# A change to a kernel

A Trainium2 kernel in raw Bass. Each change is traced through the code before it is run; then its result is given, and at the end why.

## The inputs

From the reference program:

~~~python
D_MODEL = 1024
BATCH = 1
SEQ = 256
DEPTH = 1
N_MIXERS = 2
N_ATTN_LAYERS = (DEPTH + N_MIXERS - 1) // N_MIXERS
N_FOURIER_LAYERS = DEPTH // N_MIXERS
N_DIFF_HEADS = 8
DIFF_HEAD_DIM = D_MODEL // N_DIFF_HEADS // 2
DIFF_V_DIM = 2 * DIFF_HEAD_DIM
Q_BLOCK = 128
N_FOURIER_GROUPS = 4
FOURIER_GROUP_DIM = D_MODEL // N_FOURIER_GROUPS
N_EXPERT_GROUPS = 4
EXPERTS_PER_GROUP = 4
N_EXPERTS = N_EXPERT_GROUPS * EXPERTS_PER_GROUP
EXPERT_TOP_K = 2
D_EXPERT = D_MODEL // 2
N_ADA = 6
ADA_INIT_SCALE = 0.5
EPS = 1e-6
N_ATTN_HEADS = 8
ATTN_HEAD_DIM = 64
KV_LATENT = 256
N_IDX_HEADS = 8
IDX_HEAD_DIM = 32
TOPK_MAX = 256
N_RWKV_HEADS = 8
RWKV_HEAD_DIM = 64
DECAY_LORA = 64
AAA_LORA = 64
GATE_LORA = 160
N_GROUPS = 4
EXPERTS_PER_GROUP_2 = 8
N_EXPERTS_2 = N_GROUPS * EXPERTS_PER_GROUP_2
D_EXPERT_2 = 512
TOP_K_EXPERTS = 2
NORM_EPS = 1e-6
GN_EPS = 64e-5
ATTN_W = N_ATTN_HEADS * ATTN_HEAD_DIM
RWKV_W = N_RWKV_HEADS * RWKV_HEAD_DIM
IDX_Q_W = N_IDX_HEADS * IDX_HEAD_DIM
def setup_inputs(seed=0):
    out = dict(first_inputs(seed))
    for name, value in second_inputs(seed + 1).items():
        if name != "x":
            out[name + "_2"] = value
    return out
def setup_inputs(seed=0):
    import zlib
    import numpy as np
    out = dict(_drawn_inputs(seed))
    spreads = {}
    factors = {'norm_mix': 6.666,
     'norm_ffn': 4.158,
     'attn_lam_q1': 3.155,
     'attn_lam_k1': 102.712,
     'attn_lam_q2': 6.639,
     'attn_lam_k2': 8.0,
     'attn_subln': 4.716,
     'router_group_b': 8.0,
     'router_expert_b': 7.964,
     'mix_norm_g_2': 4.313,
     'kv_norm_g_2': 28.621,
     'q_norm_g_2': 30.375,
     'k_norm_g_2': 32.938,
     'rwkv_w2_2': 5.41,
     'rwkv_a0_2': 7.459,
     'rwkv_k_k_2': 200.0,
     'rwkv_k_a_2': 8.0,
     'rwkv_ln_w_2': 200.0,
     'rwkv_ln_b_2': 197.439,
     'moe_norm_g_2': 14.388,
     'router_expert_bias_2': 32.474,
     'rwkv_w0_2': 2.686}
    for name, (base, spread) in spreads.items():
        noise = np.random.default_rng([zlib.crc32(name.encode()), seed]).standard_normal(out[name].shape)
        drawn = base * np.exp(spread * noise) if base else spread * noise
        out[name] = __import__('jax').numpy.asarray(drawn.astype(out[name].dtype))
    for name, factor in factors.items():
        out[name] = (out[name] * factor).astype(out[name].dtype)
    return out
~~~

## The kernel

This version passes the check below. Parts that the changes do not touch are left out, as marked.

~~~python
import math
from contextlib import ExitStack
import numpy as np
import concourse.bass as bass
from concourse import mybir
F32 = mybir.dt.float32
I32 = mybir.dt.int32
ALU = mybir.AluOpType
ACT = mybir.ActivationFunctionType
X = mybir.AxisListType.X
P = 128
S = 256
D = 1024
NT = S // P
KC = D // P
EPS = 1e-6
CELL = 4096
# ... lines 18 to 27 left out
    at, out = 0, {}
# ... lines 29 to 32 left out
def build(nc, inp, out, debug=None, until=99):
    ctx = ExitStack()
    with ctx:
# ... lines 36 to 38 left out
        def sem(name):
            if name not in sems:
                sems[name] = nc.alloc_semaphore(name)
            return sems[name]
# ... lines 43 to 62 left out
        side = sb("side", 2 * CELL)
        acc = sb("acc", 6 * D)
# ... lines 65 to 69 left out
        ident = sb("ident", P)
        ones = sb("ones", P)
        before = sb("before", P)
# ... lines 73 to 89 left out
        ps = [ctx.enter_context(nc.psum_tensor(f"ps{i}", [P, 512], F32)) for i in range(8)]
# ... lines 91 to 198 left out
        def gate_out2(act, i, bank):
            act.wait_ge(sem("g2_psum"), i + 1)
            act.activation(g_b[:, i // 2, i % 2 * 512:(i % 2 + 1) * 512], bank[:, :], ACT.Copy).then_inc(sem("g2_out"), 1)
# ... lines 202 to 238 left out
        def rms_scalar(act, n, scr, ready, apart=False):
            def square(t):
                act.wait_ge(sem(ready[0]), ready[1 + t])
                act.activation(scr[:, t * D:(t + 1) * D], x3[:, t, :], ACT.Square,
                               accum_out=small[:, 8 + t:9 + t]).then_inc(sem("ssq"), 1)
# ... lines 244 to 288 left out
        def hT_scalar(act, n):
            act.wait_ge(sem("modc_ready"), (1, 2, 3, 4)[n])
            for c in HT_SCALAR:
                act.wait_ge(sem("hT_psum"), 4 * n + c // 2 + 1)
                dst, src, scale, shift = hT_args(n, c)
                act.activation(dst, src, ACT.Identity, scale=scale, bias=shift).then_inc(sem("hT_done_a"), 1)
# ... lines 295 to 327 left out
        def router_scalar(act, k):
            act.wait_ge(sem("part_psum"), k + 1)
            act.activation(part_logits, ps[0][:, 0:S], ACT.Copy).then_inc(sem("part_out"), 1)
# ... lines 331 to 377 left out
        def start_pool(pool):
            p_step(pool.memset(ident[:, :], 0.0))
            pool.affine_select(out=ident[:, :], in_=ident[:, :], compare_op=ALU.not_equal, fill=1.0, base=0,
                               pattern=[[-1, P]], channel_multiplier=1).then_inc(sem("ident"), 1)
# ... lines 382 to 392 left out
        def start_tensor(pe):
            pe.wait_ge(sem("ident"), 1)
            pe.wait_ge(sem("c_loaded"), 32)
            pe.transpose(ps[2][:, 0:16], rowsC, ident[0:16, 0:16]).then_inc(sem("c_psum"), 1)
# ... lines 397 to 404 left out
            pe.transpose(ps[0][:, 0:P], rowsA, ident[:, :]).then_inc(sem("colsA_psum"), 1)
# ... lines 406 to 411 left out
        def start_scalar(act):
# ... lines 413 to 416 left out
            act.activation(rows_0, ps[1][:, :], ACT.Copy).then_inc(sem("rows_0"), 1)
# ... lines 418 to 424 left out
        H = 8
# ... lines 426 to 468 left out
        if True:
# ... lines 470 to 492 left out
            def attention_tensor(pe):
# ... lines 494 to 516 left out
                def scores(u):
                    h, t = u // NT, u % NT
                    if t == 0:
                        pe.wait_ge(sem("qk_out"), h + 1)
                    if u >= 2:
                        pe.wait_ge(sem("att_biased"), u - 1)
                    for w in range(2):
                        last = pe.matmul(ps[2 * (u % 2) + w][:, 0:S], qkT[w * 64:(w + 1) * 64, 0, h, t * P:(t + 1) * P],
                                         qkT[w * 64:(w + 1) * 64, 1, h, :], start=True, stop=True)
                    last.then_inc(sem("att_scores"), 1)
                def turn(u):
                    pe.wait_ge(sem("att_a"), u + 1)
                    if u:
                        pe.wait_ge(sem("att_aT"), u)
                    for k in range(2):
                        last = pe.transpose(ps[4][:, k * P:(k + 1) * P], sS[:, u % 3, k * P:(k + 1) * P], ident[:, :])
                    last.then_inc(sem("att_aT_psum"), 1)
                def av(u):
                    h = u // NT
                    pe.wait_ge(sem("att_aT"), u + 1)
                    pe.wait_ge(sem("v_out"), h + 1)
                    if u:
                        pe.wait_ge(sem("att_o"), u)
                    for k in range(2):
                        last = pe.matmul(ps[5][:, 0:P], aT[:, u % 2, k * P:(k + 1) * P],
                                         v3[:, k, h * P:(h + 1) * P], start=(k == 0), stop=(k == 1))
                    last.then_inc(sem("att_av"), 1)
                hT_wait(pe, 0)
                def rows_b():
                    pe.wait_ge(sem("rowsB_loaded"), 16 * N_ROWS_B)
                    pe.transpose(ps[5][:, 0:P], rowsB, ident[:, :]).then_inc(sem("colsB_psum"), 1)
# ... lines 548 to 586 left out
            def attention_scalar(act):
                hT_scalar(act, 0)
                def exponentials(u):
                    act.wait_ge(sem("att_max"), u + 1)
                    for w in range(2):
                        x = sS[:, u % 3, w * S:(w + 1) * S]
                        act.activation(x, x, ACT.Exp, bias=st_a[:, 4 * u + w:4 * u + w + 1], scale=0.125,
                                       accum_out=st_a[:, 4 * u + 2 + w:4 * u + 3 + w]).then_inc(sem("att_exp"), 1)
                def take_turned(u):
                    act.wait_ge(sem("att_aT_psum"), u + 1)
                    act.activation(aT[:, u % 2, :], ps[4][:, 0:S], ACT.Copy).then_inc(sem("att_aT"), 1)
                def square(u):
# ... lines 599 to 602 left out
                    act.activation(unused[:, :], o3[:, t, h * P:(h + 1) * P], ACT.Square,
                                   accum_out=st_a[:, 128 + t * H + h:129 + t * H + h]).then_inc(sem("o_sq"), 1)
                for h in range(H + 1):
                    a, b = 2 * h - 2, 2 * h - 1
                    if h == 1:
                        act.wait_ge(sem("lam_sums"), 1)
                        act.activation(lam[:, 2:4], lam[:, 0:2], ACT.Exp).then_inc(sem("lam_exp"), 1)
# ... lines 610 to 619 left out
                    if h < H:
                        act.wait_ge(sem("qk_psum"), h + 1)
                        act.activation(qkT[:, :, h, :], ps[6][:, :].rearrange("p (w s) -> p w s", w=2), ACT.Copy).then_inc(
# ... lines 623 to 626 left out
                    if h < H:
                        act.wait_ge(sem("v_psum"), h + 1)
                        act.activation(v3[:, :, h * P:(h + 1) * P], ps[7][:, 0:S].rearrange("p (t d) -> p t d", t=NT),
                                       ACT.Copy).then_inc(sem("v_out"), 1)
# ... lines 631 to 779 left out
        def output_scalar(act):
            for step in OT_STEPS:
                if step[0] in OT_SCALAR:
                    act.wait_ge(sem("oT_psum"), OT_STEPS.index(step) + 1)
                    for c in step:
                        act.activation(oT[:, c, :], ps[4 + c // 2][:, (c % 2) * S:(c % 2 + 1) * S], ACT.Copy, scale=sub08).then_inc(
# ... lines 786 to 846 left out
        def route(k, ne, has_bg):
            EP = ne // NG
            NR = NG + ne
            W_TAB = ROUNDS * ne + 2
            bias = tmp[:, 2560:2560 + NR]
# ... lines 852 to 873 left out
            if True:
                def route_pool(pool):
                    pool.iota(prio, pattern=[[-1, 8]], base=8, channel_multiplier=0,
                              allow_small_or_imprecise_dtypes=True).then_inc(sem("prio"), 1)
                    pool.memset(acc[:, 0:2 * D], 0.0).then_inc(sem("ada2_cleared"), 1)
# ... lines 879 to 886 left out
                def route_scalar(act):
                    act.wait_ge(sem("g_shifted"), k + 1)
                    act.activation(gs, gs, ACT.Exp).then_inc(sem("g_exp"), 1)
                    act.wait_ge(sem("d12"), k + 1)
                    act.activation(d12, d12, ACT.Exp).then_inc(sem("d12_exp"), 1)
# ... lines 892 to 958 left out
        def experts_quads(afterwards):
# ... lines 960 to 1089 left out
            def quads_scalar(act):
                def take(half, count):
                    act.wait_ge(sem("q_gat_psum"), count)
                    for c in range(4 * half, 4 * half + 4):
                        last = act.activation(xg[:, c, :], (gate_ps, up_ps)[half][:, (c % 4) * P:(c % 4 + 1) * P],
                                              ACT.Identity, scale=modc[:, 2 * KC + c:2 * KC + c + 1],
                                              bias=modc[:, 3 * KC + c:3 * KC + c + 1])
# ... lines 1097 to 1105 left out
                for h in range(2):
                    act.wait_ge(sem("q_y_done"), 2 * h + 2)
                    act.activation(x3[:, 1, h * 512:(h + 1) * 512], y_ps[2 + h][:, :], ACT.Copy).then_inc(sem("x_last1"), 1)
# ... lines 1109 to 1132 left out
        def route_quads():
            k, ne, has_bg = 1, NE_MAX, False
            EP = ne // NG
            NR = NG + ne
            bias = tmp[:, 2560:2560 + NR]
# ... lines 1138 to 1157 left out
            if True:
# ... lines 1159 to 1175 left out
                def route_scalar(act):
                    act.wait_ge(sem("g_shifted"), k + 1)
                    act.activation(gs, gs, ACT.Exp).then_inc(sem("g_exp"), 1)
                    act.wait_ge(sem("d12"), k + 1)
                    act.activation(d12, d12, ACT.Exp).then_inc(sem("d12_exp"), 1)
# ... lines 1181 to 1241 left out
        def experts(k, ne, sides, afterwards):
# ... lines 1243 to 1259 left out
            def flat(e, j, par):
                if odd(e, j, par):
                    return side[:, SPARE[e] * CELL:(SPARE[e] + 1) * CELL]
                return ring[:, (3 * e + j) * CELL:(3 * e + j + 1) * CELL]
            def dst(e, j, par):
                if odd(e, j, par):
                    return side[:, SPARE[e] * CELL:(SPARE[e] + 1) * CELL].rearrange("p (c n) -> p c n", c=KC)
# ... lines 1267 to 1310 left out
            def pairs_tensor(pe):
# ... lines 1312 to 1337 left out
                def own_rows():
                    pe.wait_ge(sem("rounds" + n), 1)
                    for t in range(NT):
                        for h in range(2):
                            pe.matmul(y_ps[2 * t + h][:, :], ident[:, :], x3[:, t, h * 512:(h + 1) * 512],
# ... lines 1343 to 1349 left out
                def pair(i, par):
# ... lines 1351 to 1362 left out
                    for t in range(NT):
                        last = pe.transpose(out_ps[1][:, t * P:(t + 1) * P], ohw[:, t, :], ident[:, :])
# ... lines 1365 to 1369 left out
                    for f in range(FC):
                        last = pe.transpose(out_ps[0][:, f * P:(f + 1) * P], hid.rearrange("p (q f) -> p f q", f=FC)[:, f, :], ident[:, :])
# ... lines 1372 to 1392 left out
            def pairs_scalar(act):
                def take(half, count):
                    act.wait_ge(sem("gat_psum" + n), count)
                    for c in range(4 * half, 4 * half + 4):
                        last = act.activation(xg[:, c, :], (gate_ps, up_ps)[half][:, (c % 4) * P:(c % 4 + 1) * P],
                                              ACT.Identity, scale=modc[:, 2 * KC + c:2 * KC + c + 1],
                                              bias=modc[:, 3 * KC + c:3 * KC + c + 1])
# ... lines 1400 to 1409 left out
                for h in range(2):
                    act.wait_ge(sem("y_done" + n), 2 * h + 2)
                    act.activation(x3[:, 1, h * 512:(h + 1) * 512], y_ps[2 + h][:, :], ACT.Copy).then_inc(sem("x_new" + n), 1)
            def pairs_vector(v):
# ... lines 1414 to 1422 left out
                def body(it, side):
# ... lines 1424 to 1434 left out
                    if side is not None:
                        side(v, it)
# ... lines 1437 to 1454 left out
        def ada2_side(eng, it):
            ws, a = acc[:, 2 * D:4 * D], acc[:, 0:2 * D]
# ... lines 1457 to 1507 left out
            debug(nc, sem, locals())
            return
        give_back()
        COUNTED = {
            "pj_psum": ("pj_q", "pj_q", "pj_kv", "pj_qi", "pj_ki"),
# ... lines 1513 to 1520 stand in the diff
        }
        def at(event, n=1):
            for names in COUNTED.values():
                if event in names:
                    return [i + 1 for i, x in enumerate(names) if x == event][n - 1]
            raise KeyError(event)
        w_in = inp["w_in_2"][0]
        sq6 = acc[:, 0:1024]
        st6 = acc[:, 3584:3840]
# ... lines 1530 to 1539 left out
        LATE_SHIFT = 11
        def shifted_product(pe, m, halves=(0, 1)):
            i = 2 + m // 4 if m < 12 else 5
            o = (m % 4) * P if m < 12 else (m - 12) * P
            n = 32 if m == 14 else P
            if o == 0 and 0 in halves:
                p2_ready(pe, i)
            before_ = [x for x in range(m) if SHIFT_BANKS[x] == SHIFT_BANKS[m]]
            if before_:
                pe.wait_ge(sem("mixed_done"), before_[-1] + 1)
            for c in range(4 * halves[0], 4 * halves[-1] + 4):
                last = pe.matmul(ps[SHIFT_BANKS[m]][0:n, 0:S], p2(i)[:, c, o:o + n], hT[:, c, :], start=(c == 0), stop=(c == KC - 1))
            if 1 in halves:
                last.then_inc(sem("pj_shift"), 1)
        def shifted_own(act, m):
            n = 32 if m == 14 else P
            act.wait_ge(sem("pj_shift"), m + 1)
            act.activation(mixed[0:n, m, :], ps[SHIFT_BANKS[m]][0:n, 0:S], ACT.Copy, scale=omm[0:n, m:m + 1]).then_inc(
                sem("mixed_own"), 1)
        def shifted_before(v, m):
            n = 32 if m == 14 else P
            v.wait_ge(sem("mixed_own"), m + 1)
            a = mixed[0:n, m, 1:S]
            v.scalar_tensor_tensor(a, ps[SHIFT_BANKS[m]][0:n, 0:S - 1], colsB[0:n, MU0 + m:MU0 + m + 1], a,
                                   ALU.mult, ALU.add).then_inc(sem("mixed_done"), 1)
# ... lines 1565 to 1576 left out
        def add_head(v, u):
# ... lines 1578 to 1586 left out
            if h == 7:
                v.tensor_copy(st6[:, 200 + t:201 + t], work[:, t, 0:1]).then_inc(sem("idx_score"), 1)
# ... lines 1589 to 1597 left out
        def head_norm(v, sq, st, act_sem, who, a):
            v.wait_ge(sem(act_sem), at(who + "_sq"))
            v_step(v.tensor_reduce(st6[:, st:st + 16], sq.rearrange("p (g d) -> p g d", d=64), X, ALU.add))
            v.tensor_scalar(st6[:, st:st + 16], st6[:, st:st + 16], 1.0 / 64, EPS, ALU.mult, ALU.add).then_inc(sem("norm_vec"), 1)
            v.wait_ge(sem(act_sem), at(who + "_root"))
            v_step(v.reciprocal(st6[:, st:st + 16], st6[:, st + 16:st + 32]))
            g = a.rearrange("p (g d) -> p g d", d=64)
            v.tensor_tensor(g, g, st6[:, st:st + 16].unsqueeze(2).broadcast_to((P, 16, 64)), ALU.mult).then_inc(sem("norm_vec"), 1)
# ... lines 1606 to 1620 left out
        if True:
# ... lines 1622 to 1670 left out
            def project_tensor(pe):
# ... lines 1672 to 1705 left out
                for m in range(4):
                    for u in range(4 * m, 4 * m + 4):
                        dots(pe, u)
                    shifted_product(pe, m)
                for m in range(4, SHIFT_NOW):
                    shifted_product(pe, m)
            def project_scalar(act):
# ... lines 1713 to 1715 left out
                for t in range(NT):
                    act.wait_ge(sem("pj_psum"), at("pj_q", t + 1))
                    act.activation(q_tok[:, t, :], ps[t][:, :], ACT.Copy).then_inc(sem("pj_out"), 1)
                act.wait_ge(sem("pj_psum"), at("pj_kv", 1))
                act.activation(tmp[:, 1024:1536], ps[2][:, :], ACT.Copy).then_inc(sem("pj_out"), 1)
                act.wait_ge(sem("pj_out"), at("pj_q_out", 2))
                act.activation(acc[:, 4096:5120], tmp[:, 0:1024], ACT.Square).then_inc(sem("pj_out"), 1)
                act.wait_ge(sem("pj_out"), at("pj_kv_out", 1))
                for t in range(NT):
                    act.activation(sq6[:, t * S:(t + 1) * S], kvl[:, t, :], ACT.Square,
                                   accum_out=st6[:, t:t + 1]).then_inc(sem("pj_out"), 1)
                act.wait_ge(sem("norm_vec"), at("lat_ms", 1))
                act.activation(st6[:, 4:6], st6[:, 2:4], ACT.Sqrt).then_inc(sem("pj_out"), 1)
                act.wait_ge(sem("norm_vec"), at("q_ms", 1))
                act.activation(st6[:, 32:48], st6[:, 16:32], ACT.Sqrt).then_inc(sem("pj_out"), 1)
                act.wait_ge(sem("pj_psum"), at("pj_qi", 1))
                act.activation(tmp[:, 1536:2048], ps[3][:, :], ACT.Copy).then_inc(sem("pj_out"), 1)
                act.wait_ge(sem("pj_psum"), at("pj_ki", 1))
                act.activation(kiT, ps[4][:, 0:S], ACT.Copy).then_inc(sem("pj_out"), 1)
                act.activation(w_idx, ps[4][:, S:S + 16], ACT.Copy, scale=1.0 / 16.0).then_inc(sem("pj_out"), 1)
                act.wait_ge(sem("omm"), 1)
                act.wait_ge(sem("mixed_zero"), 1)
                for m in range(4):
                    for u in range(4 * m, 4 * m + 4):
                        relu(act, u)
                    shifted_own(act, m)
                for m in range(4, SHIFT_NOW):
                    shifted_own(act, m)
            def project_vector(v):
# ... lines 1745 to 1758 left out
                v.tensor_scalar(st6[:, 2:4], st6[:, 0:2], 1.0 / S, EPS, ALU.mult, ALU.add).then_inc(sem("norm_vec"), 1)
                v.wait_ge(sem("pj_out"), at("lat_root", 1))
                v_step(v.reciprocal(st6[:, 6:8], st6[:, 4:6]))
                v.tensor_tensor(kvl, kvl, st6[:, 6:8].unsqueeze(2).broadcast_to((P, NT, S)), ALU.mult).then_inc(sem("norm_vec"), 1)
                head_norm(v, acc[:, 4096:5120], 16, "pj_out", "q", tmp[:, 0:1024])
                for k in range(4, ADA2_CHUNKS):
# ... lines 1765 to 1768 left out
                    shifted_before(v, k - 4)
        k_tok = side[:, 0:1024].rearrange("p (t d) -> p t d", t=NT)
        vv_tok = side[:, 1024:2048].rearrange("p (t d) -> p t d", t=NT)
        qT2 = side[:, 2048:3072].rearrange("p (c s) -> p c s", c=4)
        kT2 = side[:, 3072:4096].rearrange("p (c s) -> p c s", c=4)
        latT = side[:, 4096:4608].rearrange("p (c s) -> p c s", c=2)
# ... lines 1775 to 1787 stand in the diff
        TOPK = 64
        def load_gates(sp, i):
            p2_load(sp, GATE0 + i, p2(GATE0 + i), w_cols(w_in, GA0 + i * 512, GA0 + (i + 1) * 512))
        gates_sb = p2(GATE0).rearrange("p (k t) (w n) -> p w k t n", t=NT, w=4)
        if True:
# ... lines 1793 to 1812 left out
            def sparse_tensor(pe):
                pe.wait_ge(sem("idx_relu"), 16)
                pe.wait_ge(sem("norm_vec"), at("lat_normed", 1))
                for c in range(2):
                    for t in range(NT):
                        last = pe.transpose(ps[2][:, c * S + t * P:c * S + (t + 1) * P], kvl[:, t, c * P:(c + 1) * P], ident[:, :])
                last.then_inc(sem("turn_psum"), 1)
                pe.wait_ge(sem("norm_vec"), at("q_normed", 1))
                for c in range(4):
                    for t in range(NT):
                        last = pe.transpose(ps[c // 2][:, (c % 2) * S + t * P:(c % 2) * S + (t + 1) * P],
                                            q_tok[:, t, c * P:(c + 1) * P], ident[:, :])
                last.then_inc(sem("turn_psum"), 1)
                shifted_product(pe, SHIFT_NOW)
                pe.wait_ge(sem("kv_up_loaded"), 16)
                pe.wait_ge(sem("turn_out"), at("latT_done", 2))
# ... lines 1829 to 1836 left out
                shifted_product(pe, SHIFT_NOW + 1)
                pe.wait_ge(sem("norm_vec"), at("k_normed", 1))
                pe.wait_ge(sem("turn_out"), at("qT_done", 4))
                for c in range(4):
                    for t in range(NT):
                        last = pe.transpose(ps[c // 2][:, (c % 2) * S + t * P:(c % 2) * S + (t + 1) * P],
                                            k_tok[:, t, c * P:(c + 1) * P], ident[:, :])
                last.then_inc(sem("turn_psum"), 1)
                def scores(u):
                    h, t = unit(u)
                    jo = (h % 2) * 64
                    if u == 0:
                        pe.wait_ge(sem("turn_out"), at("kT_done", 4))
                        pe.wait_ge(sem("kv_out"), 4)
                    if u >= 4:
                        pe.wait_ge(sem("sa_biased"), u - 3)
# ... lines 1853 to 1901 stand in the diff
                act.wait_ge(sem("ada2_cols_summed"), ADA2_CHUNKS)
                for i in range(4):
                    n, t = i // 2, i % 2
                    act.wait_ge(sem("kv_psum"), i + 1)
                    act.activation((k_tok, vv_tok)[n][:, t, :], ps[3 - t][:, :], ACT.Copy).then_inc(sem("kv_out"), 1)
                    if i == 1:
                        act.wait_ge(sem("kv_out"), 2)
                        act.activation(sq6, side[:, 0:1024], ACT.Square).then_inc(sem("k_act"), 1)
                act.wait_ge(sem("norm_vec"), at("k_ms", 1))
# ... lines 1911 to 1932 stand in the diff
                    v.wait_ge(sem("turn_psum"), at("lat_psum", 1))
                    for c in range(2):
                        v.tensor_scalar(latT[:, c, :], ps[2][:, c * S:(c + 1) * S], colB("kv_norm_g_2", c), None, ALU.mult).then_inc(
                            sem("turn_out"), 1)
                def turn_q():
                    v.wait_ge(sem("turn_psum"), at("q_psum", 1))
                    for c in range(4):
                        v.tensor_scalar(qT2[:, c, :], ps[c // 2][:, (c % 2) * S:(c % 2 + 1) * S], qk_cols[:, 1:2], None,
                                        ALU.mult).then_inc(sem("turn_out"), 1)
                def turn_k():
                    v.wait_ge(sem("turn_psum"), at("k_psum", 1))
                    for c in range(4):
                        v.tensor_scalar(kT2[:, c, :], ps[c // 2][:, (c % 2) * S:(c % 2 + 1) * S], colsB[:, nB + 1:nB + 2], None,
                                        ALU.mult).then_inc(sem("turn_out"), 1)
# ... lines 1947 to 1949 left out
                for r in range(TOPK // 8):
                    for t in range(NT):
                        if r == 0:
                            v.wait_ge(sem("idx_causal"), t + 1)
                        top = st6[:, 160 + 8 * t:168 + 8 * t]
                        v_step(v.max(top, work[:, t, :]))
                        v_step(v.match_replace(work[:, t, :], top, work[:, t, :], TAKEN))
                    for x in BESIDE.get(r, ()):
                        if x == "k":
                            head_norm(v, sq6, 48, "k_act", "k", side[:, 0:1024])
                        elif isinstance(x, int):
                            shifted_before(v, x)
# ... lines 1962 to 1966 left out
                shifted_before(v, 9)
                def first(u):
                    h, t = unit(u)
                    b = lg[:, u % 3, :]
                    v.wait_ge(sem("sa_scores"), u + 1)
                    if u >= 3:
                        v.wait_ge(sem("sa_exp"), u - 2)
                    v.scalar_tensor_tensor(b, dst2[:, t, :], -2.0 ** -(h + 1), ps[u % 4][:, 0:S], ALU.mult, ALU.add).then_inc(
                        sem("sa_biased"), 1)
                    v.wait_ge(sem("sa_biased"), u + 1)
# ... lines 1977 to 2002 stand in the diff
        c5 = 5 * CELL
        def ch4(a):
            return a.rearrange("p (c s) -> p c s", c=4)
        aa, LL, kk, gg = [ring[:, c5 + i * 1024:c5 + (i + 1) * 1024] for i in range(4)]
        eP, ePrev, eN, bonus, t1, t2_ = [acc[:, i * 1024:(i + 1) * 1024] for i in range(6)]
        tl = tmp[:, :].rearrange("p (w c s) -> p w c s", w=4, c=4)
        rT_, aT_, kT_, bT_ = [tmp[:, i * 1024:(i + 1) * 1024] for i in range(4)]
        toks = side[:, 0:4096].rearrange("p (w t d) -> p w t d", w=4, t=NT)
        v_tk, k_tk, b_tk, a_tk = [toks[:, i, :, :] for i in range(4)]
        tw = side[:, 4096:4352]
        sgl = side[:, 4352:4864].rearrange("p (c s) -> p c s", c=2)
# ... lines 2014 to 2017 left out
        if True:
# ... lines 2019 to 2022 left out
            def prepare_tensor(pe):
# ... lines 2024 to 2026 left out
                    last = pe.matmul(ps[c // 2][:, (c % 2) * S:(c % 2 + 1) * S], lora[0:64, c * P:(c + 1) * P], tw[0:64, :],
                                     start=True, stop=True)
                last.then_inc(sem("prep_psum"), 1)
                for c in range(4):
                    last = pe.matmul(ps[2 + c // 2][:, (c % 2) * S:(c % 2 + 1) * S], lora[64:128, c * P:(c + 1) * P],
# ... lines 2032 to 2038 stand in the diff
                                         lora[:, 512 * (k + 1) + c * P:512 * (k + 1) + (c + 1) * P], sgl[:, k, :],
                                         start=(k == 0), stop=(k == 1))
                last.then_inc(sem("prep_psum"), 1)
                pe.wait_ge(sem("prep_vec"), at("kk_sq", 1))
                for n in range(2):
# ... lines 2044 to 2046 left out
                def turn(w, src, banks, name):
                    for c in range(4):
                        for t in range(NT):
                            last = pe.transpose(ps[banks + t][:, c * P:(c + 1) * P], ch4(src)[:, c, t * P:(t + 1) * P], ident[:, :])
                    last.then_inc(sem("prep_psum"), 1)
                turn(0, ring[:, 4 * CELL + 2048:4 * CELL + 3072], 0, "v")
# ... lines 2053 to 2068 left out
                turn(1, kT_, 2, "k")
                pe.wait_ge(sem("prep_vec"), at("tilde", 2))
                pe.wait_ge(sem("prep_act"), at("gate_out", 1))
                turn(2, bT_, 4, "b")
                pe.wait_ge(sem("prep_vec"), at("tilde", 3))
                pe.wait_ge(sem("prep_act"), at("tok_out", 1))
# ... lines 2075 to 2081 stand in the diff
                for c in range(4):
                    act.activation(ch4(ePrev)[:, c, :], ps[c // 2][:, (c % 2) * S:(c % 2 + 1) * S], ACT.Sigmoid,
                                   bias=colB("rwkv_w0_2", c)).then_inc(sem("prep_act"), 1)
                act.wait_ge(sem("prep_psum"), at("a_psum", 1))
                for c in range(4):
                    act.activation(ch4(aa)[:, c, :], ps[2 + c // 2][:, (c % 2) * S:(c % 2 + 1) * S], ACT.Sigmoid,
                                   bias=colB("rwkv_a0_2", c)).then_inc(sem("prep_act"), 1)
                act.wait_ge(sem("prep_psum"), at("gate_psum", 1))
                for n in range(2):
                    last = act.activation(gg[:, n * 512:(n + 1) * 512], ps[4 + n][:, :], ACT.Copy)
# ... lines 2092 to 2097 left out
                def tok(w, banks):
                    act.wait_ge(sem("prep_psum"), at("tok_psum", w + 1))
                    for t in range(NT):
                        last = act.activation(toks[:, w, t, :], ps[banks + t][:, :], ACT.Copy)
# ... lines 2102 to 2104 left out
                act.activation(eP, LL, ACT.Exp).then_inc(sem("prep_act"), 1)
                act.activation(eN, LL, ACT.Exp, scale=-1.0).then_inc(sem("prep_act"), 1)
                act.wait_ge(sem("prep_vec"), at("logprev", 1))
                act.activation(ePrev, ePrev, ACT.Exp).then_inc(sem("prep_act"), 1)
# ... lines 2109 to 2157 left out
        Gs = acc[:, 0:1024].rearrange("p (t h d) -> p t h d", t=NT, h=8)
        Yv = acc[:, 1024:2048].rearrange("p (t h d) -> p t h d", t=NT, h=8)
        y_tok = acc[:, 2048:3072].rearrange("p (t h d) -> p t h d", t=NT, h=8)
        MT = side[:, 4096:6144].rearrange("p (q c d) -> p q c d", q=4, c=NC)
        NN = ring[:, c5:c5 + 2048].rearrange("p (q c d) -> p q c d", q=4, c=NC)
        SS = side[:, 2048:4096].rearrange("p (q c d) -> p q c d", q=4, c=NC)
        W2 = [acc[:, 4096 + i * 1024:4096 + (i + 1) * 1024] for i in range(2)]
        exp_v = [side[:, 6144 + i * 512:6144 + (i + 1) * 512] for i in range(2)]
# ... lines 2166 to 2170 left out
        if True:
# ... lines 2172 to 2201 left out
            def recur_tensor(pe):
# ... lines 2203 to 2227 left out
                def steps(u):
# ... lines 2229 to 2266 left out
                    def turned():
                        pe.wait_ge(sem("i_gh"), 2 * u + 1)
                        pe.matmul(ps[B][js, 0:P], mat(b, UH)[:, 64:P], ident[:, :], start=True, stop=True).then_inc(sem("i_sol"), 1)
# ... lines 2270 to 2293 left out
            def recur_scalar(act):
                def steps(u):
                    h, t, js, q, b = inst(u)
                    B = 4 * b
                    def sq(n, dst):
                        def f():
                            act.wait_ge(sem(f"i_sq{b}"), 3 * (u // 2) + n)
                            k = 2 if n < 3 else 1
                            act.activation(mat(b, dst, k), ps[B + 2][:, 0:k * P], ACT.Copy).then_inc(sem(f"i_q{b}"), 1)
                        return f
                    def uh():
                        act.wait_ge(sem(f"i_u{b}"), u // 2 + 1)
                        act.activation(mat(b, UH)[:, 0:64], ps[B + 3][:, 0:64], ACT.Copy)
                        act.activation(Yv[:, t, h, :], ps[B + 3][:, 64:P], ACT.Copy).then_inc(sem(f"i_ud{b}"), 1)
                    def off():
                        act.wait_ge(sem(f"i_w{b}"), u // 2 + 1)
                        act.activation(mat(b, QA), ps[B + 2][:, 0:P], ACT.Copy).then_inc(sem(f"i_off{b}"), 1)
                    def turned():
                        act.wait_ge(sem("i_sol"), 4 * (u // 2) + 3 + u % 2)
                        act.activation(HT[js, 2 * q + t, :], ps[B][js, 0:P], ACT.Copy)
                    def nmap():
                        act.wait_ge(sem("i_maps"), u + 1)
                        act.wait_ge(sem("i_mdone"), u + 1)
                        act.activation(NN[js, q, 4 * t:4 * t + 4, :], ps[B + 2][js, S:2 * S].rearrange("p (c d) -> p c d", c=4),
                                       ACT.Copy).then_inc(sem("i_end"), 1)
                    return [sq(1, QB), sq(2, QA), sq(3, QB), uh, off, turned, nmap]
                act.wait_ge(sem("prep_vec"), at("bonus_done", 1))
                for c in range(4):
                    act.activation(ch4(bonus)[:, c, :], ch4(bonus)[:, c, :], ACT.Identity, bias=colB("rwkv_ln_b_2", c))
# ... lines 2323 to 2333 left out
            def recur_vector(v):
                def steps(u):
                    h, t, js, q, b = inst(u)
                    B = 4 * b
                    def first():
# ... lines 2339 to 2341 left out
                        v.tensor_tensor(mat(b, PTA), mat(b, QTA), ident[:, :], ALU.add).then_inc(sem(f"i_q{b}"), 1)
# ... lines 2343 to 2364 left out
                    def maps():
                        v.wait_ge(sem("i_maps"), u + 1)
                        v.tensor_tensor(MT[js, q, 4 * t:4 * t + 4, :], ps[B + 2][js, 0:S].rearrange("p (c d) -> p c d", c=4),
                                        ident[js, js].unsqueeze(1).broadcast_to((64, 4, 64)), ALU.add).then_inc(sem("i_mdone"), 1)
# ... lines 2369 to 2711 left out
~~~

## The check

Each version is built for the chip and then run in the instruction-level simulator with its race detector on. The run must end, and the outputs must be finite and agree with the reference within bounds. A version can fail by a data race, a semaphore race, a deadlock, NaN or inf, wrong values, a read of memory that it has not written, or a refusal by the build. The simulator fills memory that was never written with NaN and refuses most reads of bytes that still belong to an earlier tile.

## Change 1, to the kernel above

~~~diff
--- before.py
+++ after.py
@@ -1513,8 +1513,8 @@
             "pj_out": ("pj_q_out", "pj_q_out", "pj_kv_out", "q_sq", "lat_sq", "lat_sq", "lat_root", "q_root", "pj_qi_out", "pj_ki_out", "pj_ki_out"),
             "norm_vec": ("lat_ms", "lat_normed", "q_ms", "q_normed", "k_ms", "k_normed"),
             "k_act": ("k_sq", "k_root"),
-            "turn_psum": ("lat_psum", "q_psum", "k_psum", "oa_psum"),
-            "turn_out": ("latT_done", "latT_done", "qT_done", "qT_done", "qT_done", "qT_done", "kT_done", "kT_done", "kT_done", "kT_done", "oa_out"),
+            "turn_psum": ("lat_psum", "q_psum", "k_psum"),
+            "turn_out": ("latT_done", "latT_done", "qT_done", "qT_done", "qT_done", "qT_done", "kT_done", "kT_done", "kT_done", "kT_done"),
             "prep_psum": ("w_psum", "a_psum", "gate_psum", "kk_psum", "tok_psum", "bonus_psum", "tok_psum", "tok_psum", "tok_psum"),
             "prep_act": ("tanh", "sgl", "wa_out", "wa_out", "wa_out", "wa_out", "wa_out", "wa_out", "wa_out", "wa_out", "gate_out", "kk_root", "tok_out", "eP", "eN", "ePrev", "tok_out", "tok_out", "tok_out"),
             "prep_vec": ("kk_sq", "logdecay", "logprev", "rk_done", "tilde", "tilde", "tilde", "r_tilde", "bonus_done"),
@@ -1775,13 +1775,12 @@
         work = acc[:, 5120:5632].rearrange("p (t s) -> p t s", t=NT)
         drop = side[:, 5120:5632].rearrange("p (t s) -> p t s", t=NT)
         dst2 = side[:, 5632:6144].rearrange("p (t s) -> p t s", t=NT)
-        o_tok = side[:, 6144:7168].rearrange("p (t d) -> p t d", t=NT)
         oaT = side[:, 7168:8192].rearrange("p (c s) -> p c s", c=4)
         RL = 8
         rl = acc[:, 1024:1024 + RL * S].rearrange("p (b s) -> p b s", b=RL)
         lg = acc[:, 0:768].rearrange("p (b s) -> p b s", b=3)
-        ee = acc[:, 2560:3072].rearrange("p (b s) -> p b s", b=2)
-        eT = acc[:, 3072:3584].rearrange("p (b s) -> p b s", b=2)
+        ee = acc[:, 1024:2048].rearrange("p (b s) -> p b s", b=4)
+        eT = acc[:, 2048:3072].rearrange("p (b s) -> p b s", b=4)
         def unit(u):
             return 2 * (u // 4) + u % 2, u // 2 % NT
         TAKEN = -3.3e38
@@ -1853,49 +1852,46 @@
                     pe.matmul(ps[u % 4][:, 0:S], qT2[jo:jo + 64, h // 2, t * P:(t + 1) * P], kT2[jo:jo + 64, h // 2, :],
                               start=True, stop=True).then_inc(sem("sa_scores"), 1)
                 def turn(u):
-                    pe.wait_ge(sem("sa_exp"), u + 1)
+                    pe.wait_ge(sem("sa_norm"), u + 1)
                     if u >= 2:
                         pe.wait_ge(sem("sa_eT"), u - 1)
                     if u == 0:
                         pe.wait_ge(sem("kv_out"), 4)
                     for k in range(2):
-                        last = pe.transpose(ps[4 + u % 2][:, k * P:(k + 1) * P], ee[:, u % 2, k * P:(k + 1) * P], ident[:, :])
+                        last = pe.transpose(ps[4 + u % 2][:, k * P:(k + 1) * P], ee[:, u % 4, k * P:(k + 1) * P], ident[:, :])
                     last.then_inc(sem("sa_eT_psum"), 1)
-                def av(u):
-                    h = unit(u)[0]
-                    pe.wait_ge(sem("sa_eT"), u + 1)
-                    if u:
-                        pe.wait_ge(sem("sa_o"), u)
+                def av_pair(j):
+                    c, t = j // 2, j % 2
+                    pe.wait_ge(sem("sa_eT"), 2 * j + 2)
+                    if t == 0 and c:
+                        pe.wait_ge(sem("sa_o"), c)
+                    o = c % 2 * S + t * P
                     for k in range(2):
-                        last = pe.matmul(ps[6][:, 0:64], eT[:, u % 2, k * P:(k + 1) * P],
-                                         vv_tok[:, k, h * 64:(h + 1) * 64], start=(k == 0), stop=(k == 1))
+                        for w in range(2):
+                            h = 2 * c + w
+                            last = pe.matmul(ps[6][w * 64:(w + 1) * 64, o:o + P], vv_tok[:, k, h * 64:(h + 1) * 64],
+                                             eT[:, (2 * j + w) % 4, k * P:(k + 1) * P], start=(k == 0), stop=(k == 1))
                     last.then_inc(sem("sa_av"), 1)
                 for m in range(SHIFT_NOW + 2, LATE_SHIFT):
                     if m == LATE_SHIFT - 1:
                         for u in range(4):
                             scores(u)
                     shifted_product(pe, m)
-                for u in range(17):
-                    if u % 2 and u + 4 < 16:
-                        scores(u + 3)
-                        scores(u + 4)
-                    if u < 2:
-                        pe.wait_ge(sem("mixed_done"), LATE_SHIFT - 2 + u)
-                    if u < 16:
-                        turn(u)
-                    if u == 1:
+                for j in range(9):
+                    for u in (2 * j, 2 * j + 1):
+                        if u < 2:
+                            pe.wait_ge(sem("mixed_done"), LATE_SHIFT - 2 + u)
+                        if u < 16:
+                            turn(u)
+                    for u in (2 * j + 4, 2 * j + 5):
+                        if u < 16:
+                            scores(u)
+                    if j == 0:
                         pe.wait_ge(sem("mixed_done"), LATE_SHIFT)
-                    if u >= 1:
-                        av(u - 1)
-                    if u % 4 in (1, 2) and u < 16:
-                        shifted_product(pe, LATE_SHIFT + u // 4, (u % 4 - 1,))
-                pe.wait_ge(sem("sa_o"), 16)
-                pe.wait_ge(sem("sa_eT"), 16)
-                for c in range(4):
-                    for t in range(NT):
-                        last = pe.transpose(ps[4 + c // 2][:, (c % 2) * S + t * P:(c % 2) * S + (t + 1) * P],
-                                            o_tok[:, t, c * P:(c + 1) * P], ident[:, :])
-                last.then_inc(sem("turn_psum"), 1)
+                    if j < 8:
+                        shifted_product(pe, LATE_SHIFT + j // 2, (j % 2,))
+                    if j:
+                        av_pair(j - 1)
             def sparse_scalar(act):
                 shifted_own(act, SHIFT_NOW)
                 act.wait_ge(sem("ada2_rows_summed"), ADA2_CHUNKS)
@@ -1911,22 +1907,32 @@
                 act.activation(st6[:, 64:80], st6[:, 48:64], ACT.Sqrt).then_inc(sem("k_act"), 1)
                 for m in range(SHIFT_NOW + 1, LATE_SHIFT - 1):
                     shifted_own(act, m)
-                for u in range(17):
-                    if u < 16:
-                        act.wait_ge(sem("sa_max"), u + 1)
-                        if u >= 2:
-                            act.wait_ge(sem("sa_eT_psum"), u - 1)
-                        act.activation(ee[:, u % 2, :], lg[:, u % 3, :], ACT.Exp, bias=st6[:, 96 + u:97 + u],
-                                       accum_out=st6[:, 112 + u:113 + u]).then_inc(sem("sa_exp"), 1)
-                    if u == 0:
-                        shifted_own(act, LATE_SHIFT - 1)
-                    if u >= 1:
-                        act.wait_ge(sem("sa_eT_psum"), u)
-                        if u >= 3:
-                            act.wait_ge(sem("sa_av"), u - 2)
-                        act.activation(eT[:, (u - 1) % 2, :], ps[4 + (u - 1) % 2][:, 0:S], ACT.Copy).then_inc(sem("sa_eT"), 1)
+                def exponential(u):
+                    act.wait_ge(sem("sa_max"), u + 1)
+                    if u >= 4:
+                        act.wait_ge(sem("sa_eT_psum"), u - 3)
+                    act.activation(ee[:, u % 4, :], lg[:, u % 3, :], ACT.Exp, bias=st6[:, 96 + u:97 + u],
+                                   accum_out=st6[:, 112 + u:113 + u]).then_inc(sem("sa_exp"), 1)
+                def take_turned(u):
+                    act.wait_ge(sem("sa_eT_psum"), u + 1)
+                    if u >= 4:
+                        act.wait_ge(sem("sa_av"), (u - 4) // 2 + 1)
+                    act.activation(eT[:, u % 4, :], ps[4 + u % 2][:, 0:S], ACT.Copy).then_inc(sem("sa_eT"), 1)
+                def take_output(c):
+                    act.wait_ge(sem("sa_av"), 2 * c + 2)
+                    act.activation(oaT[:, c, :], ps[6][:, c % 2 * S:(c % 2 + 1) * S], ACT.Copy).then_inc(sem("sa_o"), 1)
+                exponential(0)
+                shifted_own(act, LATE_SHIFT - 1)
+                exponential(1)
+                for u in range(16):
+                    take_turned(u)
+                    if u + 2 < 16:
+                        exponential(u + 2)
                     if u % 4 == 3:
                         shifted_own(act, LATE_SHIFT + u // 4)
+                    if u % 4 == 1 and u > 4:
+                        take_output(u // 4 - 1)
+                take_output(3)
             def sparse_vector(v):
                 v_step(v.tensor_scalar(qk_cols[:, 1:2], colsB[:, nB:nB + 1], 0.125, None, ALU.mult))
                 def turn_lat():
@@ -1977,26 +1983,21 @@
                     v_step(v.tensor_reduce(st6[:, 208 + u % 2:209 + u % 2], b, X, ALU.max))
                     v.tensor_scalar(st6[:, 96 + u:97 + u], st6[:, 208 + u % 2:209 + u % 2], -1.0, None, ALU.mult).then_inc(
                         sem("sa_max"), 1)
-                def last_(u):
-                    h, t = unit(u)
-                    v.wait_ge(sem("sa_av"), u + 1)
+                def normalize(u):
+                    v.wait_ge(sem("sa_exp"), u + 1)
                     v_step(v.reciprocal(st6[:, 128 + u:129 + u], st6[:, 112 + u:113 + u]))
-                    v.tensor_scalar(o_tok[:, t, h * 64:(h + 1) * 64], ps[6][:, 0:64], st6[:, 128 + u:129 + u], None,
-                                    ALU.mult).then_inc(sem("sa_o"), 1)
+                    v.tensor_scalar(ee[:, u % 4, :], ee[:, u % 4, :], st6[:, 128 + u:129 + u], None,
+                                    ALU.mult).then_inc(sem("sa_norm"), 1)
                 first(0)
                 first(1)
                 shifted_before(v, LATE_SHIFT - 1)
-                for u in range(17):
+                for u in range(16):
+                    normalize(u)
                     if u + 2 < 16:
                         first(u + 2)
-                    if u >= 1:
-                        last_(u - 1)
-                    if u % 4 == 3:
-                        shifted_before(v, LATE_SHIFT + u // 4)
-                v.wait_ge(sem("turn_psum"), at("oa_psum", 1))
-                for c in range(4):
-                    ins = v.tensor_copy(oaT[:, c, :], ps[4 + c // 2][:, (c % 2) * S:(c % 2 + 1) * S])
-                ins.then_inc(sem("turn_out"), 1)
+                    if u % 4 == 0 and u:
+                        shifted_before(v, LATE_SHIFT + u // 4 - 1)
+                shifted_before(v, LATE_SHIFT + 3)
         C = 32
         NC = S // C
         r_, k_, v_ = [mixed[:, 4 * i:4 * i + 4, :] for i in range(3)]
@@ -2032,7 +2033,8 @@
                                      mixed[64:128, 12, :], start=True, stop=True)
                 last.then_inc(sem("prep_psum"), 1)
                 pe.wait_ge(sem("prep_act"), at("sgl", 1))
-                pe.wait_ge(sem("turn_out"), at("oa_out", 1))
+                pe.wait_ge(sem("sa_eT"), 16)
+                pe.wait_ge(sem("sa_o"), 4)
                 for c in range(4):
                     for k in range(2):
                         last = pe.matmul(ps[4 + c // 2][:, (c % 2) * S:(c % 2 + 1) * S],
@@ -2075,7 +2077,7 @@
                 turn(3, aT_, 0, "a")
             def prepare_scalar(act):
                 act.wait_ge(sem("mixed_done"), 15)
-                act.wait_ge(sem("sa_o"), 16)
+                act.wait_ge(sem("sa_o"), 4)
                 act.activation(tw[0:64, :], mixed[0:64, 12, :], ACT.Tanh).then_inc(sem("prep_act"), 1)
                 act.activation(sgl, mixed[:, 13:15, :], ACT.Sigmoid).then_inc(sem("prep_act"), 1)
                 act.wait_ge(sem("prep_psum"), at("w_psum", 1))
~~~

### Trace

**Step 1, inventory in diff order.**
- COUNTED: `oa_psum` and `oa_out` leave `turn_psum` (now 3) and `turn_out` (now 10).
- Buffers: `o_tok` goes. `ee` moves to acc[1024:2048] and `eT` to acc[2048:3072], four slots each.
- PE: `turn` waits on new `sa_norm`. `av_pair(j)` writes ps[6] as [64 channels, 128 queries]. The loop becomes 9 trips, and the final transposes go.
- ACT: split into `exponential`, `take_turned`, `take_output`, the last writing `oaT` and incrementing `sa_o` (4 in total).
- DVE: `normalize(u)` scales `ee` in place. `last_` and the `oaT` copy go.
- prepare: PE waits `sa_eT`>=16 and `sa_o`>=4. ACT waits `sa_o`>=4.

**Step 2, are the new acc ranges free at first write?** They cover all of `rl` (acc[1024:3072]). `exponential(0)` waits `sa_max`>=1, which DVE raises after every top-k round, and those consume the `work` that `add_head` built from `rl`. `lg` ends at 768, `st6` starts at 3584, and `work` starts at 5120. No overlap appears in the printed names. The pool code of this phase is left out.

**Step 3, is `av_pair` the right mathematics?** u=2j+w gives `unit` h=2(j//2)+w and t=j%2, matching c, t and h. For j=5: u=10,11 give h=4,5, t=1, and c=2 gives h=4,5. The stationary operand is vv_tok[keys, 64], the moving one eT[keys, 128 queries], so the output is [64,128] at partitions w*64 and column c%2*256+t*128. `take_output(c)` copies 256 columns to oaT[:, c, :], so partition w*64+d holds channel c*128+w*64+d, the layout of the old transposes. Rows of `ee` are queries, so scaling by 1/sum per partition before the transpose equals the old late scaling.

**Step 4, do the two interleaved groups damage each other?** Order is (k0,w0),(k0,w1),(k1,w0),(k1,w1). The Trainium skill's PSUM page says `first_mm` clears bits over the bank times the quadrants written: w=0 touches quadrants 0-1, w=1 touches 2-3. The groups are independent. A later t=1 start clears bits of finished t=0 columns, but not their data. Output at partition 64 with K=128 already occurs in `pe.matmul(ps[B][js, 0:P], mat(b, UH)[:, 64:P], ident...)`. These are column tiles in disjoint partitions, not row tiles.

**Step 5, can ACT read ps[6] while PE writes it?** Both column halves share one bank. `take_output(c)` waits `sa_av`>=2c+2, after pair 2c+1. The next write is av_pair(2c+2), with t=0, which waits `sa_o`>=c+1. For c=0: the read needs 2 and pair 2 needs `sa_o` 1. For c=2: the read needs 6, pair 6 needs `sa_o` 3. Reads and writes alternate strictly. The earlier user of ps[6] is closed by the `mixed_done`>=11 wait at j=0, provided product 10 is the one held there; `SHIFT_BANKS` is left out, but the old order put the same wait before the first `av`.

**Step 6, slot reuse.** `exponential(u)` overwrites ee[u%4] after `sa_eT_psum`>=u-3, which is turn(u-4). `take_turned(u)` overwrites eT[u%4] after `sa_av`>=(u-4)//2+1: u=4 and 5 need 1, u=10 needs 4, u=15 needs 6, exactly the pair that read u-4. ps[4+u%2] is guarded by `sa_eT`>=u-1. `first(u)` reuses lg[u%3] after `sa_exp`>=u-2. `turn` reads `ee` after `sa_norm`>=u+1, which itself follows `sa_exp`. The reciprocal is wrapped in `v_step`, as dependent DVE operations elsewhere are.

**Step 7, first trips by hand.** DVE: first 0, first 1, shifted_before 10, normalize 0, first 2, normalize 1, first 3. ACT: exp 0, own 10, exp 1, take 0, exp 2. PE: scores 0-3, product 10, turn 0 (`mixed_done` 9, norm 1), turn 1, scores 4 (biased 1) and 5 (biased 2), product 11 half 0. At j=1: turn 2 and 3, scores 6 and 7 (biased 3, 4; first(3) is at DVE trip 1), 11 half 1, pair 0. ACT trip 3: take 3, exp 5, own 11. DVE trip 4: normalize 4, first 6 (scores 7), shifted_before 11. PE j=2 turn 5 needs norm 6, after that shifted_before; it needs own 11, issued after exp 5, whose first(5) is at DVE trip 3. No cycle.

**Step 8, middle trip.** PE j=3: turn 7 needs norm 8, hence exp 7, which ACT issues at trip 5 before `take_output(0)`. That output needs `sa_av` 2, from pair 1 at j=2, already issued. Pair 2 needs `sa_o` 1. At j=4: product 12 is complete, and 13 half 0 needs `mixed_done` 13, DVE trip 8; own 12 is ACT trip 7 and needs `pj_shift` 13 from j=3. `take_turned(10)` needs `sa_av` 4, pair 3 at j=4. It closes.

**Step 9, last trips.** j=6: product 14 half 0 needs `mixed_done` 14, DVE trip 12; own 13 is ACT trip 11. Turn 13 needs norm 14, after own 13 and exp 13, both earlier. j=7: turn 15 needs exp 15, ACT trip 13, ahead of take_output(2), which needs `sa_av` 6 from j=6. Pair 6 then gets `sa_o` 3. At j=8 only pair 7 runs, with `sa_eT` 16, and take_output(3) gets 8. ACT owns 14 at trip 15, DVE does 14 last, for a total of 15.

**Step 10, `oaT` is now written early.** side[7168:8192] receives its first copy at ACT trip 5. The other printed side tenants of this phase are k/vv_tok, qT2, kT2, latT, drop and dst2, all ending by 6144. If weights for the key/value projection sat there, ACT's earlier `kv_psum`>=4 waits order those reads first.

**Step 11, removed waits.** DVE no longer waits for `sa_av` 16 or `oa_psum`. Its remaining cover is `sa_exp` 16 and `mixed_own` 15; own 14 follows take 15 on ACT, so `lg`, `ee` and the transposes are finished, but pairs 6-7 may still read `eT` and `vv_tok`. Would a DVE write into acc[2048:3072], the name `eN`, race? The printed writer of `eN` is ACT, after `sa_o`>=4. Work from `logdecay` onward follows `wa_out`, also after that wait. Only the code up to `kk_sq` could run early; its lines are left out, so its destination is unconfirmed.

**Step 12, prepare on PE and ACT.** ps[4..5] for gates: old readers end at `sa_eT` 16. `sa_o` 4 covers ps[6] and `oaT`. ACT's `ePrev` and `eN` writes follow `sa_o` 4, hence `sa_av` 8. Every printed wait on `sa_o` uses the new total; no printed reference to `oa_out` survives.

**Step 13, weighing.** No printed line breaks. The riskiest new access is the shared ps[6] bank, closed by `pe.wait_ge(sem("sa_o"), c)`. What remains is the unseen start of DVE's prepare code and any hidden old-total wait. The forecast is that the version passes.

Verdict before the run: it passes the check (chance of passing: 77 in 100).

### Result

The version passed the check.

## Why change 1 passed

A near version deadlocked:

~~~text
DeadlockException: Deadlock detected!
simulate(): machine quiescent with 52 timeline(s) still parked — deadlock:
  core 0 I-2638: parked on SemWait { wait: SyncWait { sync_type: semaphore, id: 111, ant_name: Some("prep_act"), wait_mode: sem_ge_imm, wait_value: Some(11), wait_reg: None }, receive_overhead_ns: 0 }
  core 0 I-2964: parked on SemWait { wait: SyncWait { sync_type: semaphore, id: 111, ant_name: Some("prep_act"), wait_mode: sem_ge_imm, wait_value: Some(18), wait_reg: None }, receive_overhead_ns: 35 }
[cut]
~~~

From that version to this one:

~~~diff
--- before.py
+++ after.py
@@ -2078,5 +2078,5 @@
             def prepare_scalar(act):
                 act.wait_ge(sem("mixed_done"), 15)
-                act.wait_ge(sem("sa_o"), 16)
+                act.wait_ge(sem("sa_o"), 4)
                 act.activation(tw[0:64, :], mixed[0:64, 12, :], ACT.Tanh).then_inc(sem("prep_act"), 1)
                 act.activation(sgl, mixed[:, 13:15, :], ACT.Sigmoid).then_inc(sem("prep_act"), 1)
~~~

The easiest thing to break was the meaning of `sa_o`. The replaced `last_(u)` raised it 16 times. Now only `take_output(c)` raises it: at u = 5, 9 and 13 inside the loop, then `take_output(3)`, so 4 in all.

`act.wait_ge(sem("sa_o"), 4)` in `prepare_scalar` matches that total, as does `pe.wait_ge(sem("sa_o"), 4)` on the tensor queue. The fourth increment follows `sa_av` >= 8, so all eight pairs have finished reading `ee`'s turned copies and `vv_tok`.

The near version differs only in keeping 16 on the scalar queue. That wait can never be met, so `tanh`, `sgl` and everything after them never issue. The message fits: instructions sit on `prep_act` >= 11, which is `gate_out`, and >= 18, the third `tok_out`. The scalar wait itself is likely in the cut part. The deciding rule comes from the code: a wait value must not exceed the increments that can reach it.

Bank ps[6] also holds. `pe.wait_ge(sem("sa_o"), c)` keeps pair 2c from writing before the previous copy is out, and the two interleaved groups lie in different quadrants, whose bits the PSUM page treats as independent.

The trace in hindsight. The forecast was right. Step 12 decided it, with the total of 4 from step 1.

Its words "Every printed wait on `sa_o` uses the new total" are false for `av_pair`, which waits for 1, 2 and 3; only the two prepare waits use 4. Step 5 had those values right.

The other recounted numbers hold. Steps 8 and 9 take `mixed_done` 13 and 14 as required by products 13 and 14, which rests on the left-out `SHIFT_BANKS`. Step 10's weights clause and step 11's unseen start of the vector engine's prepare code were open too. The pass settles these doubts for the simulated run only; nothing on a chip was run.

To carry over. When a change moves a semaphore's increments to another engine and a coarser unit, recount the total and check every wait on that name, including those in the next phase on other queues.
